# A change to a kernel

A Trainium2 kernel in Tile for eight cores. Each change is traced through the code before it is run; then its result is given, and at the end why.

## The inputs

From the reference program:

~~~python
D_MODEL = 2048
BATCH = 1
SEQ = 512
DEPTH = 1
CHUNK = 64
HEAD_DIM = 128
N_HEADS_SB = 8
N_HEADS_FOX = 8
W_SB = N_HEADS_SB * HEAD_DIM
W_FOX = N_HEADS_FOX * HEAD_DIM
MIX_WIDTH = W_SB + W_FOX
IN_COLS = 3 * W_SB + 3 * W_FOX + N_HEADS_FOX
D_FF = 4 * D_MODEL
Q_BLOCK = 128
EPS = 1e-6
kernel_name = "hybrid_stickbreaking_fox_block"
_drawn_inputs = setup_float32
def setup_float32(seed: int = 0) -> dict:
    key = jax.random.key(0)
    ks = jax.random.split(key, 12)
    f32 = jnp.float32
    x = jax.random.normal(ks[0], (BATCH, SEQ, D_MODEL), f32)
    g_attn = 1.0 + 0.05 * jax.random.normal(ks[1], (DEPTH, D_MODEL), f32)
    w_in = jax.random.normal(ks[2], (DEPTH, D_MODEL, IN_COLS), f32) * D_MODEL ** -0.5
    b_f = jax.random.uniform(ks[3], (DEPTH, N_HEADS_FOX), f32, 1.0, 4.0)
    g_out_sb = 1.0 + 0.05 * jax.random.normal(ks[4], (DEPTH, W_SB), f32)
    g_out_fox = 1.0 + 0.05 * jax.random.normal(ks[5], (DEPTH, W_FOX), f32)
    w_out = jax.random.normal(ks[6], (DEPTH, MIX_WIDTH, D_MODEL), f32) * MIX_WIDTH ** -0.5
    g_mlp = 1.0 + 0.05 * jax.random.normal(ks[7], (DEPTH, D_MODEL), f32)
    w_up = jax.random.normal(ks[8], (DEPTH, D_MODEL, D_FF), f32) * D_MODEL ** -0.5
    w_down = jax.random.normal(ks[9], (DEPTH, D_FF, D_MODEL), f32) * D_FF ** -0.5
    g_final = 1.0 + 0.05 * jax.random.normal(ks[10], (D_MODEL,), f32)
    return {"x": x, "g_attn": g_attn, "w_in": w_in, "b_f": b_f,
            "g_out_sb": g_out_sb, "g_out_fox": g_out_fox, "w_out": w_out,
            "g_mlp": g_mlp, "w_up": w_up, "w_down": w_down, "g_final": g_final}
def setup_float32(seed=0):
    import zlib
    import numpy as np
    out = dict(_drawn_inputs(seed))
    spreads = {}
    factors = {}
    for name, (base, spread) in spreads.items():
        noise = np.random.default_rng([zlib.crc32(name.encode()), seed]).standard_normal(out[name].shape)
        drawn = base * np.exp(spread * noise) if base else spread * noise
        out[name] = __import__('jax').numpy.asarray(drawn.astype(out[name].dtype))
    for name, factor in factors.items():
        out[name] = (out[name] * factor).astype(out[name].dtype)
    return out
def setup_inputs():
    return {k: jnp.asarray(v).astype(jnp.bfloat16) for k, v in setup_float32(0).items()}
~~~

## The kernel

This version passes the check below. Lines that stand in the diff are not repeated here, as marked.

~~~python
import numpy as np
from concourse import mybir, bass
BF = mybir.dt.bfloat16
F32 = mybir.dt.float32
ACT = mybir.ActivationFunctionType
OP = mybir.AluOpType
AX = mybir.AxisListType
EPS = 1e-6
SCALE = 128 ** -0.5
BIG = -1.0e30
def input_shard_spec():
    a = ("core_a", "core_b", "hbm")
    return {"w_up": (None, None, a), "w_down": (None, a, None)}
def kernel(tc, ins, outs):
    nc = tc.nc
    x, w_in, w_out = ins["x"], ins["w_in"], ins["w_out"]
    w_up, w_down = ins["w_up"], ins["w_down"]
# ... lines 18 to 27 stand in the diff
    with es:
        cp = es.enter_context(tc.sbuf_pool(name="cp", bufs=1))
        wp = es.enter_context(tc.sbuf_pool(name="wp", bufs=1))
        rp = es.enter_context(tc.sbuf_pool(name="rp", bufs=1))
        sp = es.enter_context(tc.sbuf_pool(name="sp", bufs=2))
        pp = es.enter_context(tc.psum_pool(name="pp", bufs=1))
        def ps(shape, dt=F32):
            return pp.tile(shape, dt, tag="mm", name="mm", bufs=3)
        def pz(shape, dt=F32):
            return pp.tile(shape, dt, tag="pz", name="pz", bufs=3)
        def pt_(shape, dt=F32):
            return pp.tile(shape, dt, tag="pt", name="pt", bufs=2)
        nc.scalar.preload_act_table_set("natural_log_exp_and_others")
        es.enter_context(tc.manual_schedule(engines={mybir.EngineType.PE,mybir.EngineType.DVE,mybir.EngineType.Activation}))
        early = tc.sbuf_pool(name="early", bufs=1)
        ep = early.__enter__()
        xt = []
        for i in range(4):
            xt.append(ep.tile([128, 2048], BF, name=f"x{i}"))
        def load_x(i):
            nc.sync.dma_start(out=xt[i][:], in_=x[0, i * 128:(i + 1) * 128, :])
        def load_w(dst, col, n=128):
            nc.sync.dma_start(
                out=dst,
                in_=w_in[0, :, bass.ds(sp_pid * n + col, n)].rearrange("(k p) c -> p k c", p=128))
        wq_s = ep.tile([128, 16, 128], BF, name="wq_s")
# ... lines 54 to 102 stand in the diff
        identf = cp.tile([128, 128], F32, name="identf")
        g.affine_select(out=identf[:], in_=onesf[:], pattern=[[-1, 128]], compare_op=OP.is_equal,
                        fill=0.0, base=0, channel_multiplier=1)
        epsb = cp.tile([128, 1], F32, name="epsb")
# ... lines 107 to 134 stand in the diff
        nc.vector.tensor_copy(gT[:], gp[:, 0:16])
        hT = [ep.tile([128, 16, 256], BF, name=f"hT{h}") for h in range(2)]
        def rstd_of(ss, n):
            lnv = sp.tile([128, 1], F32, tag="lnv", name="lnv", bufs=4)
            nc.scalar.activation(lnv[:], ss, ACT.Ln, bias=epsb[:], scale=1.0 / n)
            r = sp.tile([128, 1], F32, tag="rstd", name="rstd", bufs=4)
            nc.scalar.activation(r[:], lnv[:], ACT.Exp, scale=-0.5)
            return r
        rr = [None] * 4
        rb = cp.tile([128, 512], F32, name="rb")
        rbs = cp.tile([128, 512], F32, name="rbs")
        def norm_block(i):
            h, b = i // 2, i % 2
            for kq in range(2):
                tp = ps([128, 8, 128], BF)
                for k in range(8):
                    kk = kq * 8 + k
                    nc.tensor.transpose(tp[:, k, :], xt[i][:, kk * 128:(kk + 1) * 128], ident[:])
                nc.vector.tensor_tensor(
                    out=hT[h][:, kq * 8:(kq + 1) * 8, b * 128:(b + 1) * 128], in0=tp[:],
                    in1=gT[:, kq * 8:(kq + 1) * 8].unsqueeze(2).to_broadcast([128, 8, 128]), op=OP.mult)
            junk = sp.tile([128, 2048], BF, tag="part", name="part", bufs=2)
            ss = sp.tile([128, 1], F32, tag="ss", name="ss", bufs=4)
            nc.scalar.activation(junk[:], xt[i][:], ACT.Square, accum_out=ss[:])
            lnv = sp.tile([128, 1], F32, tag="lnv", name="lnv", bufs=4)
            nc.scalar.activation(lnv[:], ss[:], ACT.Ln, bias=epsb[:], scale=1.0 / 2048)
            r = cp.tile([128, 1], F32, name=f"rr{i}")
            nc.scalar.activation(r[:], lnv[:], ACT.Exp, scale=-0.5)
            rr[i] = r
        def norm_bcast(i):
            dg = sp.tile([128, 128], F32, tag="dg", name="dg")
            nc.vector.tensor_scalar(out=dg[:], in0=identf[:], scalar1=rr[i][:], scalar2=None, op0=OP.mult)
            p = pt_([128, 128])
# ... lines 168 to 178 stand in the diff
        kf = cp.tile([128, 512], BF, name="kf")
        vs = [cp.tile([128, 128], BF, name=f"vs{i}") for i in range(4)]
        vf = [cp.tile([128, 128], BF, name=f"vf{i}") for i in range(4)]
        fl = [cp.tile([128, 2], F32, name=f"fl{h}") for h in range(2)]
        def qkv_t(dst, w, h, sc, pre=None):
            p = ps([128, 256])
            for k in range(16):
                nc.tensor.matmul(p[:], lhsT=w[:, k, :], rhs=hT[h][:, k, :], start=(k == 0), stop=(k == 15))
            if pre is not None:
                for i in pre:
# ... lines 189 to 205 stand in the diff
            e = sp.tile([128, 2], F32, tag="g_e", name="g_e")
# ... lines 207 to 225 stand in the diff
            ss = sp.tile([128, 1], F32, tag="hss", name="hss", bufs=4)
            if rs is None:
                nc.scalar.activation(junk[:], o[:], ACT.Square, accum_out=ss[:])
            else:
                nc.scalar.activation(junk[:], o[:], ACT.Square, scale=rs[:], accum_out=ss[:])
            r = rstd_of(ss[:], 128.0)
            on = sp.tile([128, 128], BF, tag="on", name="on", bufs=4)
            if rs is None:
                nc.vector.tensor_scalar(out=on[:], in0=o[:], scalar1=r[:], scalar2=None, op0=OP.mult)
            else:
                nc.vector.tensor_scalar(out=on[:], in0=o[:], scalar1=r[:], scalar2=rs[:], op0=OP.mult, op1=OP.mult)
            yield
            tp = pt_([128, 128], BF)
            nc.tensor.transpose(tp[:], on[:], ident[:])
            nc.vector.tensor_scalar(out=mixT[i][:, head, :], in0=tp[:], scalar1=gT2[:, 16 + head:17 + head],
                                    scalar2=None, op0=OP.mult)
# ... lines 242 to 281 stand in the diff
                nc.scalar.activation(a[:], z[:], ACT.Exp)
                aT[jp] = a
            yield
            gens = []
            for b in range(2):
                i = 2 * h + b
                o = pt_([128, 128])
                for j in range(i + 1):
                    nc.tensor.matmul(o[:], lhsT=aT[j // 2][:, j % 2, b * 128:(b + 1) * 128], rhs=vs[j][:],
                                     start=(j == 0), stop=(j == i))
                gn = head_out(i, 0, o, None)
                next(gn)
                gens.append(gn)
            yield
            for gn in gens:
                fin_gen(gn)
        def fox(i):
# ... lines 299 to 315 stand in the diff
            for j in range(i + 1):
                nc.tensor.transpose(tp[:, j, :], p[:, j * 128:(j + 1) * 128], ident[:])
            pT = sp.tile([128, 4, 128], BF, tag="pT", name="pT")
            nc.vector.tensor_copy(pT[:, 0:i + 1, :], tp[:, 0:i + 1, :])
            yield
            o = pt_([128, 128])
            for j in range(i + 1):
                nc.tensor.matmul(o[:], lhsT=pT[:, j, :], rhs=vf[j][:], start=(j == 0), stop=(j == i))
            gn = head_out(i, 1, o, rs)
            next(gn)
            yield
            fin_gen(gn)
        def fin_gen(gn):
            for _ in gn:
# ... lines 330 to 337 stand in the diff
        def evac4(pt, banks):
            for c in range(4):
                if c % 2 == 0:
                    nc.scalar.activation(pt[:, c * 512:(c + 1) * 512], banks[c][:], ACT.Copy)
                else:
                    nc.vector.tensor_copy(pt[:, c * 512:(c + 1) * 512], banks[c][:])
        def outproj(cc, i):
            banks = []
            for c in range(4):
                p = ps([128, 512])
                for hd in range(2):
                    nc.tensor.matmul(p[:], lhsT=mixT[i][:, hd, :], rhs=wo[:, hd, c * 512:(c + 1) * 512],
                                     start=(hd == 0), stop=(hd == 1))
                banks.append(p)
# ... lines 352 to 394 stand in the diff
                for k in range(16):
                    nc.tensor.matmul(p[:], lhsT=wu[f // 2][:, k, (f % 2) * 128:(f % 2 + 1) * 128],
                                     rhs=hh[h][:, :, :, k, :], start=(k == 0), stop=(k == 15))
                r = sp.tile([128, 256], BF, tag="ur", name="ur", bufs=3)
                nc.scalar.activation(r[:], p[:], ACT.Relu)
                t = sp.tile([128, 256], BF, tag="u", name="u", bufs=12)
# ... lines 401 to 428 stand in the diff
                in_=fin[i][:])
# ... lines 430 to 512 stand in the diff
            u1 = []
            g1 = up(1, u1)
            e0, e1, e2, e3 = [final(cc, i, rcv2, fin) for i in range(4)]
# ... lines 516 to 527 stand in the diff
~~~

## The check

Each version is built for the chip and then run in the instruction-level simulator with its race detector on. The run must end, and the outputs must be finite and agree with the reference within bounds. A version can fail by a data race, a semaphore race, a deadlock, NaN or inf, wrong values, a read of memory that it has not written, or a refusal by the build. The simulator fills memory that was never written with NaN and refuses most reads of bytes that still belong to an earlier tile. Tile gives a tile its slot at its first write; tiles of one tag take their slots in the order in which the code first writes them, while other ready work may be reordered; a deadlock over slots is found when the kernel is built.

## Change 1, to the kernel above

~~~diff
--- before.py
+++ after.py
@@ -18,10 +18,9 @@
     out = outs[0]
     G8 = [list(range(8))]
     sp_pid = nc.sync.partition_id()
-    tab = np.zeros((128, 32), np.float32)
+    tab = np.zeros((128, 16), np.float32)
     for p in range(128):
         tab[p, p % 16] = 1.0
-        tab[p, 16 + p // 8] = 1.0
     tab_d = nc.inline_tensor(tab)
     from contextlib import ExitStack
     es = ExitStack()
@@ -54,49 +53,45 @@
         wk_s = ep.tile([128, 16, 128], BF, name="wk_s")
         wq_f = ep.tile([128, 16, 128], BF, name="wq_f")
         wk_f = ep.tile([128, 16, 128], BF, name="wk_f")
-        wv = ep.tile([128, 16, 257], BF, name="wv")
+        wvf = ep.tile([128, 16, 129], BF, name="wvf")
+        wvs = ep.tile([128, 16, 128], BF, name="wvs")
         load_x(0)
-        grow = cp.tile([34, 128], BF, name="grow")
+        grow = cp.tile([50, 128], BF, name="grow")
         nc.sync.dma_start(out=grow[0:16, :], in_=ins["g_attn"][0].rearrange("(k p) -> k p", p=128))
         load_x(1)
-        load_w(wq_s[:], 0)
+        load_w(wq_f[:], 3072)
         load_x(2)
         load_x(3)
-        load_w(wk_s[:], 1024)
+        load_w(wk_f[:], 4096)
         nc.sync.dma_start(out=grow[16:32, :], in_=ins["g_mlp"][0].rearrange("(k p) -> k p", p=128))
         nc.sync.dma_start(out=grow[32:33, :], in_=ins["g_out_sb"][0:1, bass.ds(sp_pid * 128, 128)])
         nc.sync.dma_start(out=grow[33:34, :], in_=ins["g_out_fox"][0:1, bass.ds(sp_pid * 128, 128)])
+        nc.sync.dma_start(out=grow[34:50, :], in_=ins["g_final"][:].rearrange("(k p) -> k p", p=128))
         bfr = cp.tile([128, 1], BF, name="bfr")
         nc.sync.dma_start(out=bfr[:], in_=ins["b_f"][0, bass.ds(sp_pid, 1)].partition_broadcast(128))
-        load_w(wq_f[:], 3072)
-        load_w(wk_f[:], 4096)
-        load_w(wv[:, :, 0:128], 2048)
-        load_w(wv[:, :, 128:256], 5120)
-        load_w(wv[:, :, 256:257], 6144, 1)
-        tabs = cp.tile([128, 32], F32, name="tabs")
+        load_w(wvf[:, :, 0:128], 5120)
+        load_w(wvf[:, :, 128:129], 6144, 1)
+        load_w(wq_s[:], 0)
+        load_w(wk_s[:], 1024)
+        load_w(wvs[:], 2048)
+        tabs = cp.tile([128, 16], F32, name="tabs")
         nc.sync.dma_start(out=tabs[:], in_=tab_d[:])
         wo = wp.tile([128, 2, 2048], BF, name="wo")
         nc.sync.dma_start(out=wo[:, 0, :], in_=w_out[0, bass.ds(sp_pid * 128, 128), :])
         nc.sync.dma_start(out=wo[:, 1, :], in_=w_out[0, bass.ds(sp_pid * 128 + 1024, 128), :])
-        xres = []
+        xr = cp.tile([64, 2048], BF, name="xr")
         for b in range(4):
-            t = cp.tile([128, 256], BF, name=f"xres{b}")
-            nc.sync.dma_start(out=t[:], in_=x[0, bass.ds(sp_pid * 16 + b * 128, 16), :]
-                              .rearrange("t (c d) -> (t c) d", c=8))
-            xres.append(t)
-        gfin = cp.tile([128, 256], BF, name="gfin")
-        nc.sync.dma_start(out=gfin[:], in_=ins["g_final"][:].rearrange("(c d) -> c d", c=8)
-                          .unsqueeze(0).to_broadcast([16, 8, 256]))
+            nc.sync.dma_start(out=xr[b * 16:(b + 1) * 16, :], in_=x[0, bass.ds(sp_pid * 16 + b * 128, 16), :])
         wu = []
         for c in range(4):
             t = wp.tile([128, 16, 256], BF, name=f"wu{c}")
             nc.sync.dma_start(out=t[:], in_=w_up[0, :, c * 256:(c + 1) * 256].rearrange("(k p) c -> p k c", p=128))
             wu.append(t)
         g = nc.gpsimd
-        ones = cp.tile([128, 512], BF, name="ones")
+        ones = cp.tile([128, 128], BF, name="ones")
         g.memset(ones[:], 1.0)
         ident = cp.tile([128, 128], BF, name="ident")
-        g.affine_select(out=ident[:], in_=ones[:, 0:128], pattern=[[-1, 128]], compare_op=OP.is_equal,
+        g.affine_select(out=ident[:], in_=ones[:], pattern=[[-1, 128]], compare_op=OP.is_equal,
                         fill=0.0, base=0, channel_multiplier=1)
         onesf = cp.tile([128, 128], F32, name="onesf")
         g.memset(onesf[:], 1.0)
@@ -107,28 +102,24 @@
         g.memset(epsb[:], EPS)
         zer = cp.tile([128, 512], BF, name="zer")
         g.memset(zer[:], 0.0)
-        nones = cp.tile([128, 512], BF, name="nones")
+        nones = cp.tile([128, 128], BF, name="nones")
         g.memset(nones[:], -1.0)
+        ntx = cp.tile([128, 128], BF, name="ntx")
+        g.affine_select(out=ntx[:], in_=nones[:], pattern=[[1, 128]], compare_op=OP.is_ge,
+                        fill=0.0, base=0, channel_multiplier=-1)
+        mq = cp.tile([128, 128], BF, name="mq")
+        g.affine_select(out=mq[:], in_=zer[:, 0:128], pattern=[[-1, 128]], compare_op=OP.is_ge,
+                        fill=BIG, base=0, channel_multiplier=1)
         negm = cp.tile([128, 2, 256], BF, name="negm")
         g.affine_select(out=negm[:], in_=zer[:].rearrange("p (a b) -> p a b", a=2), pattern=[[-128, 2], [1, 256]],
                         compare_op=OP.is_gt, fill=BIG, base=0, channel_multiplier=-1)
         ntri = cp.tile([128, 128], BF, name="ntri")
-        g.affine_select(out=ntri[:], in_=nones[:, 0:128], pattern=[[-1, 128]], compare_op=OP.is_ge,
+        g.affine_select(out=ntri[:], in_=nones[:], pattern=[[-1, 128]], compare_op=OP.is_ge,
                         fill=0.0, base=0, channel_multiplier=1)
-        ntx = cp.tile([128, 512], BF, name="ntx")
-        g.affine_select(out=ntx[:], in_=nones[:], pattern=[[1, 512]], compare_op=OP.is_ge,
-                        fill=0.0, base=0, channel_multiplier=-1)
-        mq = cp.tile([128, 128], BF, name="mq")
-        g.affine_select(out=mq[:], in_=zer[:, 0:128], pattern=[[-1, 128]], compare_op=OP.is_ge,
-                        fill=BIG, base=0, channel_multiplier=1)
-        sel = cp.tile([128, 8, 16, 8], BF, name="sel")
-        g.memset(sel[:], 0.0)
-        for c in range(8):
-            g.tensor_copy(sel[:, c, :, c], tabs[:, 0:16])
-        gsum = cp.tile([128, 16, 8], F32, name="gsum")
-        g.tensor_copy(gsum[:], tabs[:, 16:32].unsqueeze(2).to_broadcast([128, 16, 8]))
         bf32 = cp.tile([128, 1], F32, name="bf32")
         g.tensor_copy(bf32[:], bfr[:])
+        esel = cp.tile([128, 16], BF, name="esel")
+        g.tensor_copy(esel[:], tabs[:])
         gT = cp.tile([128, 16], F32, name="gT")
         gp = pt_([128, 64], BF)
         nc.tensor.transpose(gp[:, 0:16], grow[0:16, :], ident[0:16, 0:16])
@@ -168,11 +159,11 @@
             nc.tensor.matmul(p[:], lhsT=onesf[:], rhs=dg[:], start=True, stop=True)
             nc.vector.tensor_copy(rb[:, i * 128:(i + 1) * 128], p[:])
             nc.vector.tensor_scalar(out=rbs[:, i * 128:(i + 1) * 128], in0=p[:], scalar1=SCALE, scalar2=None, op0=OP.mult)
-        gT2 = cp.tile([128, 18], F32, name="gT2")
+        gT2 = cp.tile([128, 34], F32, name="gT2")
         def gains2():
             gp2 = pt_([128, 64], BF)
-            nc.tensor.transpose(gp2[:, 0:34], grow[:, :], ident[0:34, 0:34])
-            nc.vector.tensor_copy(gT2[:], gp2[:, 16:34])
+            nc.tensor.transpose(gp2[:, 0:50], grow[:, :], ident[0:50, 0:50])
+            nc.vector.tensor_copy(gT2[:], gp2[:, 16:50])
         qs = cp.tile([128, 512], BF, name="qs")
         ks = cp.tile([128, 512], BF, name="ks")
         qf = cp.tile([128, 512], BF, name="qf")
@@ -189,17 +180,21 @@
                     norm_bcast(i)
             nc.vector.tensor_tensor(out=dst[:, h * 256:(h + 1) * 256], in0=p[:],
                                     in1=(rbs if sc else rb)[:, h * 256:(h + 1) * 256], op=OP.mult)
-        def qkv_v(i):
+        def qkv_v(i, fox_side):
             h, b = i // 2, i % 2
-            p = ps([128, 257])
+            n = 129 if fox_side else 128
+            w = wvf if fox_side else wvs
+            p = ps([128, n])
             for k in range(16):
-                nc.tensor.matmul(p[:], lhsT=hT[h][:, k, b * 128:(b + 1) * 128], rhs=wv[:, k, :],
+                nc.tensor.matmul(p[:], lhsT=hT[h][:, k, b * 128:(b + 1) * 128], rhs=w[:, k, :],
                                  start=(k == 0), stop=(k == 15))
-            nc.vector.tensor_scalar(out=fl[h][:, b:b + 1], in0=p[:, 256:257], scalar1=rr[i][:], scalar2=bf32[:],
-                                    op0=OP.mult, op1=OP.add)
-            nc.vector.tensor_scalar(out=vs[i][:], in0=p[:, 0:128], scalar1=rr[i][:], scalar2=None, op0=OP.mult)
-            nc.scalar.activation(vf[i][:], p[:, 128:256], ACT.Copy, scale=rr[i][:])
-        lfb = {}
+            if fox_side:
+                nc.vector.tensor_scalar(out=fl[h][:, b:b + 1], in0=p[:, 128:129], scalar1=rr[i][:], scalar2=bf32[:],
+                                        op0=OP.mult, op1=OP.add)
+            nc.scalar.activation((vf if fox_side else vs)[i][:], p[:, 0:128], ACT.Copy, scale=rr[i][:])
+        lfs = []
+        dgh = cp.tile([128, 4, 128], BF, name="dgh")
+        dgl = cp.tile([128, 4, 128], BF, name="dgl")
         def gates(h):
             ab = sp.tile([128, 2], F32, tag="g_ab", name="g_ab")
             nc.scalar.activation(ab[:], fl[h][:], ACT.Abs)
@@ -207,19 +202,33 @@
             nc.scalar.activation(e[:], ab[:], ACT.Exp, scale=-1.0)
             l = sp.tile([128, 2], F32, tag="g_l", name="g_l")
             nc.scalar.activation(l[:], e[:], ACT.Ln, bias=1.0)
+            yield
             lf = sp.tile([128, 2], F32, tag="g_lf", name="g_lf")
             nc.vector.scalar_tensor_tensor(out=lf[:], in0=fl[h][:], scalar=0.0, in1=l[:], op0=OP.min, op1=OP.subtract)
-            hib = sp.tile([128, 2], BF, tag="g_hi", name="g_hi")
+            hib = cp.tile([128, 2], BF, name=f"lfh{h}")
             nc.vector.tensor_copy(hib[:], lf[:])
-            lo = sp.tile([128, 2], F32, tag="g_lo", name="g_lo")
-            nc.vector.tensor_tensor(out=lo[:], in0=lf[:], in1=hib[:], op=OP.subtract)
+            lob = cp.tile([128, 2], BF, name=f"lfl{h}")
+            nc.vector.tensor_tensor(out=lob[:], in0=lf[:], in1=hib[:], op=OP.subtract)
+            lfs.append((hib, lob))
+            yield
+            cps = pt_([128, 2])
             for b in range(2):
                 i = 2 * h + b
-                th = cp.tile([128, 128], BF, name=f"lfh{i}")
-                tl = cp.tile([128, 128], BF, name=f"lfl{i}")
-                nc.vector.tensor_scalar(out=th[:], in0=ones[:, 0:128], scalar1=lf[:, b:b + 1], scalar2=None, op0=OP.mult)
-                nc.vector.tensor_scalar(out=tl[:], in0=ones[:, 0:128], scalar1=lo[:, b:b + 1], scalar2=None, op0=OP.mult)
-                lfb[i] = (th, tl)
+                for j in range(i + 1):
+                    for t in range(2):
+                        nc.tensor.matmul(cps[:, b:b + 1], lhsT=(ntx if j == i else nones)[:],
+                                         rhs=lfs[j // 2][t][:, j % 2:j % 2 + 1], start=(b == 0 and j == 0 and t == 0),
+                                         stop=True, skip_group_check=True)
+            cs = sp.tile([128, 2], F32, tag="g_c", name="g_c")
+            nc.vector.tensor_copy(cs[:], cps[:])
+            chi = sp.tile([128, 2], BF, tag="g_chi", name="g_chi")
+            nc.vector.tensor_copy(chi[:], cs[:])
+            clo = sp.tile([128, 2], F32, tag="g_clo", name="g_clo")
+            nc.vector.tensor_tensor(out=clo[:], in0=cs[:], in1=chi[:], op=OP.subtract)
+            for b in range(2):
+                i = 2 * h + b
+                nc.vector.tensor_scalar(out=dgh[:, i, :], in0=ident[:], scalar1=cs[:, b:b + 1], scalar2=None, op0=OP.mult)
+                nc.vector.tensor_scalar(out=dgl[:, i, :], in0=ident[:], scalar1=clo[:, b:b + 1], scalar2=None, op0=OP.mult)
         mixT = [cp.tile([128, 2, 128], BF, name=f"mixT{i}") for i in range(4)]
         def head_out(i, head, o, rs):
             junk = sp.tile([128, 128], BF, tag="hj", name="hj")
@@ -242,40 +251,40 @@
         def sb(h):
             n2 = h + 1
             q = qs[:, h * 256:(h + 1) * 256]
-            zp, hi, lo = [], [], []
-            for jp in range(n2):
+            zp, hi, lo, abt = {}, {}, {}, {}
+            for jp in reversed(range(n2)):
                 z = pz([128, 2, 256])
-                nc.tensor.matmul(z[:], lhsT=ident[:],
-                                 rhs=(negm[:] if jp == h else zer[:].rearrange("p (a b) -> p a b", a=2)),
-                                 start=True, stop=True)
                 for jj in range(2):
                     j = 2 * jp + jj
-                    nc.tensor.matmul(z[:, jj, :], lhsT=ks[:, j * 128:(j + 1) * 128], rhs=q, start=False, stop=True,
+                    nc.tensor.matmul(z[:, jj, :], lhsT=ks[:, j * 128:(j + 1) * 128], rhs=q, start=(jj == 0), stop=True,
                                      skip_group_check=True)
-                zp.append(z)
+                if jp == h:
+                    nc.tensor.matmul(z[:], lhsT=ident[:], rhs=negm[:], start=False, stop=True, skip_group_check=True)
+                zp[jp] = z
             for jp in reversed(range(n2)):
-                z = zp[jp]
                 ab = sp.tile([128, 2, 256], F32, tag="ab", name="ab")
-                nc.scalar.activation(ab[:], z[:], ACT.Abs)
+                nc.scalar.activation(ab[:], zp[jp][:], ACT.Abs)
                 nc.scalar.activation(ab[:], ab[:], ACT.Exp, scale=-1.0)
                 nc.scalar.activation(ab[:], ab[:], ACT.Ln, bias=1.0)
+                abt[jp] = ab
+                yield
                 s = sp.tile([128, 2, 256], F32, tag="spl", name="spl")
-                nc.vector.scalar_tensor_tensor(out=s[:], in0=z[:], scalar=0.0, in1=ab[:], op0=OP.max, op1=OP.add)
+                nc.vector.scalar_tensor_tensor(out=s[:], in0=zp[jp][:], scalar=0.0, in1=ab[:], op0=OP.max, op1=OP.add)
                 th = sp.tile([128, 2, 256], BF, tag="sphi", name="sphi", bufs=3)
                 nc.vector.tensor_copy(th[:], s[:])
                 tl = sp.tile([128, 2, 256], BF, tag="splo", name="splo", bufs=3)
                 nc.vector.tensor_tensor(out=tl[:], in0=s[:], in1=th[:], op=OP.subtract)
-                hi.insert(0, th)
-                lo.insert(0, tl)
-            yield
-            aT = [None] * n2
+                hi[jp] = th
+                lo[jp] = tl
+            yield
+            aT = {}
             for jp in reversed(range(n2)):
                 z = zp[jp]
                 for jj in range(2):
                     j = 2 * jp + jj
                     seq = [(jq, t) for jq in range(j, 2 * n2) for t in (hi, lo)]
                     for n, (jq, t) in enumerate(seq):
-                        nc.tensor.matmul(z[:, jj, :], lhsT=(ntri[:] if jq == j else nones[:, 0:128]),
+                        nc.tensor.matmul(z[:, jj, :], lhsT=(ntri[:] if jq == j else nones[:]),
                                          rhs=t[jq // 2][:, jq % 2, :], start=False, stop=True,
                                          skip_group_check=True)
                 a = sp.tile([128, 2, 256], BF, tag="aT", name="aT", bufs=3)
@@ -299,17 +308,16 @@
             nk = (i + 1) * 128
             z = pz([128, 512])
             nc.tensor.matmul(z[:, 0:nk], lhsT=qf[:, i * 128:(i + 1) * 128], rhs=kf[:, 0:nk], start=True, stop=True)
-            for j in range(i + 1):
-                for t in range(2):
-                    nc.tensor.matmul(z[:, j * 128:nk], lhsT=lfb[j][t][:], rhs=ntx[:, 0:nk - j * 128],
-                                     start=False, stop=True, skip_group_check=True)
+            for d in (dgh, dgl):
+                nc.tensor.matmul(z[:, 0:nk], lhsT=ones[:], rhs=d[:, 0:i + 1, :], start=False, stop=True,
+                                 skip_group_check=True)
             nc.tensor.matmul(z[:, i * 128:nk], lhsT=ident[:], rhs=mq[:], start=False, stop=True, skip_group_check=True)
-            nm = sp.tile([128, 1], F32, tag="nm", name="nm")
+            nm = sp.tile([128, 1], F32, tag="nm", name="nm", bufs=4)
             nc.vector.tensor_reduce(out=nm[:], in_=z[:, 0:nk], axis=AX.X, op=OP.max, negate=True)
-            p = sp.tile([128, 512], BF, tag="pf", name="pf")
-            s = sp.tile([128, 1], F32, tag="psm", name="psm")
+            p = sp.tile([128, 512], BF, tag="pf", name="pf", bufs=3)
+            s = sp.tile([128, 1], F32, tag="psm", name="psm", bufs=4)
             nc.scalar.activation(p[:, 0:nk], z[:, 0:nk], ACT.Exp, bias=nm[:], accum_out=s[:])
-            rs = sp.tile([128, 1], F32, tag="prs", name="prs")
+            rs = sp.tile([128, 1], F32, tag="prs", name="prs", bufs=4)
             nc.vector.reciprocal(rs[:], s[:])
             yield
             tp = pt_([128, 4, 128], BF)
@@ -330,8 +338,8 @@
                 pass
         rcv = [rp.tile([128, 2048], BF, name=f"rcv{b}") for b in range(4)]
         hh = [rp.tile([128, 2, 8, 16, 16], BF, name=f"hh{h}") for h in range(2)]
-        x1 = [cp.tile([128, 256], F32, name=f"x1_{b}") for b in range(4)]
-        r2 = [cp.tile([128, 1], F32, name=f"r2_{b}") for b in range(4)]
+        wT = [cp.tile([128, 16, 16], F32, name=f"wT{b}") for b in range(4)]
+        ev2 = [cp.tile([128, 16], F32, name=f"ev2_{b}") for b in range(4)]
         def a2a(cc, sem, dst, src):
             inc = cc.remote_dma_broadcast_einops(dst[:], src[:], remote_sem=sem, rearrange="R (S t) f -> S (R t) f")
             cc.wait_inc(sem, inc, acquire=[dst[:]])
@@ -352,43 +360,42 @@
             pt = sp.tile([128, 2048], BF, tag="part", name="part", bufs=2)
             evac4(pt, banks)
             a2a(cc, cc.sems[i], rcv[i], pt)
-        def sum8(rc):
-            y = pz([128, 256])
-            for c in range(8):
-                nc.tensor.matmul(y[:], lhsT=sel[:, c, :, :], rhs=rc[:, c * 256:(c + 1) * 256], start=(c == 0), stop=(c == 7))
+        def sum8(rc, i=None):
+            y = pz([128, 16, 16])
+            if i is not None:
+                for k in range(16):
+                    nc.tensor.matmul(y[:, k, :], lhsT=xr[:, k * 128:(k + 1) * 128], rhs=ident[0:64, i * 16:(i + 1) * 16],
+                                     start=(k == 0), stop=True, skip_group_check=True)
+            for k in range(16):
+                nc.tensor.matmul(y[:, k, :], lhsT=rc[:, k * 128:(k + 1) * 128], rhs=esel[:],
+                                 start=(k == 0 and i is None), stop=True, skip_group_check=True)
             return y
-        def gsq(src):
-            junk = sp.tile([128, 256], BF, tag="j2", name="j2")
-            ss = sp.tile([128, 1], F32, tag="ss2", name="ss2")
-            nc.scalar.activation(junk[:], src, ACT.Square, accum_out=ss[:])
-            gs = pt_([128, 1])
-            nc.tensor.matmul(gs[:], lhsT=gsum[:].rearrange("p a b -> p (a b)"), rhs=ss[:], start=True, stop=True)
+        def colsum(sq):
+            gs = pt_([128, 16])
+            for k in range(16):
+                nc.tensor.matmul(gs[:], lhsT=ones[:], rhs=sq[:, k, :], start=(k == 0), stop=(k == 15))
             return gs
+        def bk(t):
+            return t[:].unsqueeze(1).to_broadcast([128, 16, 16])
+        def bt(t):
+            return t.unsqueeze(2).to_broadcast([128, 16, 16])
         def mid(cc, i):
             h, b = i // 2, i % 2
-            y = sum8(rcv[i])
-            nc.vector.tensor_tensor(out=x1[i][:], in0=y[:], in1=xres[i][:], op=OP.add)
-            xb = sp.tile([128, 256], BF, tag="xb", name="xb")
-            nc.vector.tensor_copy(xb[:], x1[i][:])
-            yield
-            tp = pt_([128, 2, 128], BF)
-            for hf in range(2):
-                nc.tensor.transpose(tp[:, hf, :], xb[:, hf * 128:(hf + 1) * 128], ident[:])
+            y = sum8(rcv[i], i)
             xs = sp.tile([128, 16, 16], BF, tag="xs", name="xs")
-            nc.vector.tensor_tensor(
-                out=xs[:].rearrange("p (c a) t -> p a t c", a=2),
-                in0=tp[:].rearrange("p a (t c) -> p a t c", c=8),
-                in1=gT2[:, 0:16].rearrange("p (c a) -> p a c", a=2).unsqueeze(2).to_broadcast([128, 2, 16, 8]),
-                op=OP.mult)
+            nc.vector.tensor_tensor(out=xs[:], in0=y[:], in1=bt(gT2[:, 0:16]), op=OP.mult)
             inc = cc.remote_dma_broadcast_einops(hh[h][:, b].rearrange("p r k t -> p r (k t)"),
                                                  xs[:].rearrange("p k t -> p (k t)"),
                                                  remote_sem=cc.sems[4 + i], repeat="R p f -> S p R f")
             cc.wait_inc(cc.sems[4 + i], inc, acquire=[hh[h][:, b].rearrange("p r k t -> p r (k t)")])
-            yield
-            gs = gsq(x1[i][:])
-            v = sp.tile([128, 1], F32, tag="v2", name="v2")
+            sq = sp.tile([128, 16, 16], BF, tag="sq", name="sq")
+            nc.scalar.activation(sq[:], y[:], ACT.Square)
+            yield
+            gs = colsum(sq)
+            v = sp.tile([128, 16], F32, tag="v2", name="v2")
             nc.vector.tensor_scalar(out=v[:], in0=gs[:], scalar1=1.0 / 2048, scalar2=EPS, op0=OP.mult, op1=OP.add)
-            nc.vector.reciprocal(r2[i][:], v[:])
+            nc.vector.tensor_tensor(out=wT[i][:], in0=y[:], in1=bk(v), op=OP.mult)
+            nc.vector.scalar_tensor_tensor(out=ev2[i][:], in0=v[:], scalar=EPS, in1=v[:], op0=OP.mult, op1=OP.mult)
         def up(h, u):
             for f in range(8):
                 p = ps([128, 256])
@@ -401,28 +408,50 @@
                 nc.vector.tensor_tensor(out=t[:], in0=r[:], in1=r[:], op=OP.mult)
                 u.append(t)
                 yield
-        def down(cc, i, u, rcv2):
+        def down(cc, i, u, rcv2, hook=None):
             b = i % 2
             banks = []
             for c in range(4):
                 p = ps([128, 512])
                 for f in range(8):
-                    nc.tensor.matmul(p[:], lhsT=u[f][:, b * 128:(b + 1) * 128], rhs=wd[f // 2][:, f % 2, c * 512:(c + 1) * 512],
+                    nc.tensor.matmul(p[:], lhsT=u[f][:, b * 128:(b + 1) * 128], rhs=wd[c][:, f, :],
                                      start=(f == 0), stop=(f == 7))
-                banks.append(p)
-            pt = sp.tile([128, 2048], BF, tag="part", name="part", bufs=2)
-            evac4(pt, banks)
+                if c == 0:
+                    pt = sp.tile([128, 2048], BF, tag="part", name="part", bufs=2)
+                if c % 2 == 0:
+                    nc.scalar.activation(pt[:, c * 512:(c + 1) * 512], p[:], ACT.Copy)
+                else:
+                    nc.vector.tensor_copy(pt[:, c * 512:(c + 1) * 512], p[:])
+                if hook is not None and c in hook:
+                    hook[c]()
             a2a(cc, cc.sems[i], rcv2[i], pt)
         def final(cc, i, rcv2, fin):
             y = sum8(rcv2[i])
-            xo = sp.tile([128, 256], F32, tag="xo", name="xo")
-            nc.vector.scalar_tensor_tensor(out=xo[:], in0=y[:], scalar=r2[i][:], in1=x1[i][:], op0=OP.mult, op1=OP.add)
-            yield
-            gs = gsq(xo[:])
-            r = rstd_of(gs[:], 2048.0)
-            fo = sp.tile([128, 256], BF, tag="fo", name="fo")
-            nc.vector.scalar_tensor_tensor(out=fo[:], in0=xo[:], scalar=r[:], in1=gfin[:], op0=OP.mult, op1=OP.mult)
-            inc = cc.remote_dma_broadcast_einops(fin[i][:], fo[:], remote_sem=cc.sems[4 + i], repeat="R p f -> S p R f")
+            s = sp.tile([128, 16, 16], F32, tag="xo", name="xo")
+            nc.vector.tensor_tensor(out=s[:], in0=y[:], in1=wT[i][:], op=OP.add)
+            sq = sp.tile([128, 16, 16], BF, tag="sq", name="sq")
+            nc.scalar.activation(sq[:], s[:], ACT.Square)
+            sg = sp.tile([128, 16, 16], F32, tag="sg", name="sg")
+            nc.vector.tensor_tensor(out=sg[:], in0=s[:], in1=bt(gT2[:, 18:34]), op=OP.mult)
+            yield
+            gs = colsum(sq)
+            m = sp.tile([128, 16], F32, tag="v2", name="v2")
+            nc.vector.scalar_tensor_tensor(out=m[:], in0=gs[:], scalar=1.0 / 2048, in1=ev2[i][:], op0=OP.mult, op1=OP.add)
+            nc.scalar.activation(m[:], m[:], ACT.Ln)
+            r = sp.tile([128, 16], F32, tag="r3", name="r3")
+            nc.scalar.activation(r[:], m[:], ACT.Exp, scale=-0.5)
+            ft = sp.tile([128, 2, 16, 8], BF, tag="ft", name="ft")
+            nc.vector.tensor_tensor(out=ft[:].rearrange("p a t c -> p c a t"),
+                                    in0=sg[:].rearrange("p (c a) t -> p c a t", a=2),
+                                    in1=r[:].unsqueeze(1).unsqueeze(1).to_broadcast([128, 8, 2, 16]), op=OP.mult)
+            yield
+            tp = pt_([128, 2, 128], BF)
+            for a in range(2):
+                nc.tensor.transpose(tp[:, a, :], ft[:, a, :, :].rearrange("p t c -> p (t c)"), ident[:])
+            fo = sp.tile([128, 2, 128], BF, tag="fo", name="fo")
+            nc.vector.tensor_copy(fo[:], tp[:])
+            inc = cc.remote_dma_broadcast_einops(fin[i][:], fo[:].rearrange("p a d -> p (a d)"),
+                                                 remote_sem=cc.sems[4 + i], repeat="R p f -> S p R f")
             cc.wait_inc(cc.sems[4 + i], inc, acquire=[fin[i][:]])
             nc.sync.dma_start(
                 out=out[0, i * 128:(i + 1) * 128, :].rearrange("(r t) (c d) -> (t c) r d", r=8, c=8),
@@ -430,83 +459,91 @@
         with tc.collective(replica_groups=G8, shared_outs=[t[:] for t in rcv] + [t[:] for t in hh], sems=8) as cc:
             norm_block(0)
             norm_block(1)
-            qkv_t(qs, wq_s, 0, 1, (0, 1))
+            qkv_t(qf, wq_f, 0, 1, (0, 1))
             norm_block(2)
             norm_block(3)
-            qkv_t(qs, wq_s, 1, 1, (2, 3))
             gains2()
+            qkv_t(kf, wk_f, 0, 0)
+            qkv_t(qf, wq_f, 1, 1, (2, 3))
+            qkv_v(0, 1)
+            qkv_v(1, 1)
+            ga = gates(0)
+            next(ga)
+            qkv_t(kf, wk_f, 1, 0)
+            next(ga)
+            qkv_v(2, 1)
+            qkv_v(3, 1)
+            gb = gates(1)
+            next(gb)
+            fin_gen(ga)
+            qkv_t(qs, wq_s, 0, 1)
+            next(gb)
+            f0, f1, f2, f3 = [fox(i) for i in range(4)]
+            next(f0)
+            next(f1)
             qkv_t(ks, wk_s, 0, 0)
+            fin_gen(gb)
             s0 = sb(0)
+            next(s0)
+            next(f0)
+            next(f1)
+            next(s0)
+            next(f2)
+            qkv_t(qs, wq_s, 1, 1)
+            next(f0)
+            next(f1)
+            next(s0)
+            fin_gen(f0)
+            fin_gen(f1)
             qkv_t(ks, wk_s, 1, 0)
-            next(s0)
             s1 = sb(1)
-            qkv_t(qf, wq_f, 0, 1)
+            next(s1)
+            next(f2)
+            qkv_v(0, 0)
+            qkv_v(1, 0)
             next(s1)
             next(s0)
-            qkv_t(qf, wq_f, 1, 1)
-            qkv_t(kf, wk_f, 0, 0)
+            next(f2)
             next(s1)
-            qkv_t(kf, wk_f, 1, 0)
-            qkv_v(0)
-            qkv_v(1)
-            gates(0)
-            next(s0)
-            f0, f1, f2, f3 = [fox(i) for i in range(4)]
-            qkv_v(2)
-            next(f0)
-            next(f1)
+            qkv_v(2, 0)
             fin_gen(s0)
-            qkv_v(3)
-            gates(1)
-            next(f0)
-            next(f1)
+            next(f3)
+            qkv_v(3, 0)
+            fin_gen(f2)
             next(s1)
-            next(f0)
-            next(f1)
-            next(f2)
             next(f3)
-            fin_gen(f0)
-            fin_gen(f1)
+            outproj(cc, 0)
+            next(f3)
+            next(s1)
+            outproj(cc, 1)
+            fin_gen(f3)
             fin_gen(s1)
-            outproj(cc, 0)
-            next(f2)
-            next(f3)
-            outproj(cc, 1)
-            next(f2)
-            next(f3)
             m0, m1, m2, m3 = [mid(cc, i) for i in range(4)]
             next(m0)
-            fin_gen(f2)
-            fin_gen(f3)
             outproj(cc, 2)
-            next(m0)
-            next(m1)
-            outproj(cc, 3)
             next(m1)
             fin_gen(m0)
+            outproj(cc, 3)
             fin_gen(m1)
+            early.__exit__(None, None, None)
+            lp = es.enter_context(tc.sbuf_pool(name="lp", bufs=1))
+            wd = [lp.tile([128, 8, 512], BF, name=f"wd{c}") for c in range(4)]
+            fin = [lp.tile([128, 8, 256], BF, name=f"fin{b}") for b in range(4)]
             u0 = []
             g0 = up(0, u0)
             next(g0)
             next(m2)
             next(g0)
-            next(m2)
+            fin_gen(m2)
             next(m3)
             next(g0)
-            next(m3)
-            fin_gen(m2)
-            next(g0)
             fin_gen(m3)
+            for c in range(4):
+                nc.vector.tensor_copy(wd[c][0:1, 0, 0:1], ident[0:1, 0:1])
+            for c in range(4):
+                nc.sync.dma_start(out=wd[c][:], in_=w_down[0, :, c * 512:(c + 1) * 512].rearrange("(k p) c -> p k c", p=128))
             fin_gen(g0)
-        early.__exit__(None, None, None)
-        lp = es.enter_context(tc.sbuf_pool(name="lp", bufs=1))
-        wd = []
-        for c in range(4):
-            t = lp.tile([128, 2, 2048], BF, name=f"wd{c}")
-            nc.sync.dma_start(out=t[:], in_=w_down[0, c * 256:(c + 1) * 256, :].rearrange("(k p) c -> p k c", p=128))
-            wd.append(t)
         rcv2 = rcv
-        fin = [lp.tile([128, 8, 256], BF, name=f"fin{b}") for b in range(4)]
         with tc.collective(replica_groups=G8, shared_outs=[t[:] for t in rcv2] + [t[:] for t in fin], sems=8) as cc:
             down(cc, 0, u0, rcv2)
             down(cc, 1, u0, rcv2)
@@ -516,12 +553,14 @@
             next(g1)
             next(e0)
             next(g1)
+            next(e0)
+            next(e1)
+            next(g1)
             fin_gen(e0)
             next(e1)
             next(g1)
             fin_gen(e1)
             fin_gen(g1)
             down(cc, 2, u1, rcv2)
-            down(cc, 3, u1, rcv2)
-            fin_gen(e2)
+            down(cc, 3, u1, rcv2, {1: lambda: next(e2), 2: lambda: next(e2), 3: lambda: fin_gen(e2)})
             fin_gen(e3)
~~~

### Trace

1. The diff in order.
 - `tab` shrinks to 16 columns.
 - `wv` splits into `wvf` (129 columns) and `wvs` (128). `grow` grows to 50 rows with `g_final` at 34:50. Loads are reordered, `xr` [64,2048] replaces `xres`, and `gfin` goes.
 - `ones`, `nones` and `ntx` shrink to 128 columns. `sel` and `gsum` go and `esel` comes.
 - `gT2` is 34 wide. `qkv_v` has two sides. `gates` becomes a generator that fills `dgh`/`dgl`.
 - `sb` starts z by `jj == 0` and yields more often. `fox` uses `dgh`/`dgl`.
 - `sum8` gives [feature, k, token]. `mid`, `down` and `final` are rewritten.
 - The schedule is reordered, and `early` exits inside the first collective.

2. Names. Are any removed ones still read? `lfb`, `sel`, `gsum`, `gfin`, `xres`, `x1` and `r2` appear only in removed printed lines. `rstd_of` still serves `head_out`. `zer` still feeds `mq` and `negm`.

3. Gains. `gp2[:, 0:50]` takes 50 bf16 columns (an even count) from 50 partitions with `ident[0:50, 0:50]`, inside a 64-wide tile. `gp2[:, 16:50]` is 34 columns. 0:16 is g_mlp, 16 and 17 are the head gains, and 18:34 is g_final, as `bt(gT2[:, 18:34])` reads it. All five row ranges of `grow` are loaded by DMA.

4. Gates. `ntx[s,t]` is -1 where t >= s, so `cps[:, b]` is minus the inclusive sum C. The start flag comes once, at b=0, j=0, t=0. Does column 1 then add to stale data? The Trainium skill says a first_mm matmul clears the bits of the whole 2 KiB bank over the written quadrants. Column 1's first matmul therefore overwrites and the next adds. For h=1, j=0..3 reads `lfs[0]` and `lfs[1]`. The second `next(ga)` appends the first pair, and the second `next(gb)` comes before `fin_gen(gb)`.

5. Fox. `ones` transposed times diag(cs) puts -C[t] in every row, which is what the removed loop summed. `dgh` is the bf16 of cs and `dgl` the remainder. f0 and f1 first run after `fin_gen(ga)`, which writes blocks 0 and 1. f2 runs after `fin_gen(gb)`. The 3-D rhs against a 2-D output has the form of `rhs=hh[h][:, :, :, k, :]` into `p[:]`, with equal counts.

6. Stick-breaking. z is 2*256*4 = 2048 bytes, one bank. jj=0 clears the bits and writes, jj=1 overwrites clear columns, and `negm` then adds to both. Later `start=False` sums find set bits. A masked z of -1e30 gives softplus 0 and weight 0, as before.

7. Yields. sb(0) has four yields; the schedule gives `next(s0)` four times, then `fin_gen`. sb(1) has two loop yields and three more; five `next(s1)` precede its `fin_gen`. Each fox has three, matched for f0 to f3. V sources: `qkv_v(0,0)` and `(1,0)` come before the fourth `next(s0)`, and `qkv_v(3,0)` before the fifth `next(s1)`. All fox values come much earlier. `outproj(i)` always follows both finishing generators of tile i.

8. Slots. Does any per-engine order make a cycle? pz has three: s1 holds two while f3 takes the third, whose last reader is issued in the same segment. In mid, y lives across a yield, but at most y0 and y1 are live. Every pt tile is consumed inside its segment. sphi/splo peak at one plus two of three. `on` peaks at three of four. `outproj` writes four mm tiles over three slots, but the ACT copy of bank 0 depends on nothing from the fourth group, so PE can wait for it.

9. `sum8`. For `mid`, k=0 of the xr loop clears the 1 KiB region's whole bank, k=1..15 overwrite clear columns, and the 16 rc matmuls add. For `final`, k=0 of rc clears. xr row b*16+t is token pid*16+b*128+t, and `ident[0:64, i*16:(i+1)*16]` picks tile i. rcv partitions are (R t), so `esel[p, p % 16]` sums the eight cores. In the suspect pair of K=64 and K=128 writes to one bank, the 64-row operand always starts at partition 0 and the 128-row one uses every row, so there are no disjoint row tiles to run side by side.

10. `mid` reads y from DVE (xs) and from ACT (Square) with no data edge between them. Two engines on one bank and quadrant collide even as reads. Tile serialises any same-bank pair of two engines within a tensor, which closes it. The same rule orders `qkv_v`'s DVE column and ACT copy. Each new DVE instruction has at most one PSUM tensor input: y with `bt`/`bk`, gs with `ev2`, y with `wT`.

11. Algebra. v = mean(x1²)+eps and s = y2 + x1·v, so the block result is s/v. Its norm is s·rsqrt(mean(s²)+eps·v²), and `ev2` is EPS·v·v. Squares kept in bf16 only add small independent rounding to a sum of 2048.

12. Output layout. `ft` is [a,t,c] with k = 2c+a. The 4-D operands [128,8,2,16] have three free dims, as the removed `xs` instruction had. The transposes give partition (t c) and free (a d), so feature c*256+a*128+d matches `"(r t) (c d) -> (t c) r d"`.

13. Space. Growth: xr 4096 against 2048+512 for xres and gfin, pf +1024, sq 1024, sg 2048, ft 1024. Removal: sel 2048, gsum 512, 2304 from the shortened constants, xb and j2 2048. The sum falls slightly. lp stays at 32768+16384 bytes.

14. Early exit. Could the `wd` DMAs land on hT or weights still in use? All readers of `early` tiles are traced before the exit. The DVE copies into `wd[c][0:1, 0, 0:1]` are the first writes and take the slots after release; the DMA then follows by a tracked write-after-write. `wd[c][:, f, :]` holds rows f*128+p, matching `u[f]`. How `tc.collective` treats a pool closed inside it is not printed.

15. Second collective. `final` has two yields. e0 and e1 get two nexts each before `fin_gen`; e2 gets its segments from hooks at c=1, 2, 3; e3 runs whole. Could e2's waits inside `down(3)` block the tile-3 send on every core? They need only down(2)'s sends and tile 2's broadcast, which every core issues before its own wait. The u tag (12 slots) recycles u0 after `down(1)`.

16. Weighing: no fault is found. The riskiest new access is the `wd` tiles over `early`'s bytes, whose slots the `nc.vector.tensor_copy(wd[c][0:1, 0, 0:1], ...)` lines claim after release. Next is the pair of reads of y on two engines, closed by Tile's bank tracking. The forecast is a pass.

Verdict before the run: it passes the check (chance of passing: 77 in 100).

### Result

The version passed the check.

## Why change 1 passed

A near version deadlocked:

~~~text
concourse.bass_interp.DeadlockException: Deadlock detected!
Tile prs_683 (needed by I-684, InstReciprocal from kernel.py::321) is waiting for a slot of tag 'prs' (without tag= or offset=, a tile's tag is its name) of pool 'sp' (bufs=2); all of that tag's slots are held by prs_593, prs_605.
If the tiles on a line above must be live at the same time, raise bufs= for their tag or give some of them another tag.
Core 0, ins I-702, InstTensorTensor from kernel.py::181 deadlocked waiting for instruction I-684, InstReciprocal from kernel.py::321 to start in instruction I-702
[cut]
~~~

From that version to this one:

~~~diff
--- before.py
+++ after.py
@@ -313,10 +313,10 @@
                                  skip_group_check=True)
             nc.tensor.matmul(z[:, i * 128:nk], lhsT=ident[:], rhs=mq[:], start=False, stop=True, skip_group_check=True)
-            nm = sp.tile([128, 1], F32, tag="nm", name="nm")
+            nm = sp.tile([128, 1], F32, tag="nm", name="nm", bufs=4)
             nc.vector.tensor_reduce(out=nm[:], in_=z[:, 0:nk], axis=AX.X, op=OP.max, negate=True)
-            p = sp.tile([128, 512], BF, tag="pf", name="pf")
-            s = sp.tile([128, 1], F32, tag="psm", name="psm")
+            p = sp.tile([128, 512], BF, tag="pf", name="pf", bufs=3)
+            s = sp.tile([128, 1], F32, tag="psm", name="psm", bufs=4)
             nc.scalar.activation(p[:, 0:nk], z[:, 0:nk], ACT.Exp, bias=nm[:], accum_out=s[:])
-            rs = sp.tile([128, 1], F32, tag="prs", name="prs")
+            rs = sp.tile([128, 1], F32, tag="prs", name="prs", bufs=4)
             nc.vector.reciprocal(rs[:], s[:])
             yield
~~~

The riskiest place is the lifetime of `rs` in `fox`. It is written by `nc.vector.reciprocal(rs[:], s[:])` in the first segment and last read in the third, where `head_out(i, 1, o, rs)` uses it as an activation scale and in the multiply that makes `on`.

The new schedule runs the first and second segments of `f0` and `f1`, then `next(f2)`, and only later, after `qkv_t(qs, wq_s, 1, 1)`, their third. Three `prs` tiles are therefore live at once. `prs` with `bufs=4` holds them; `f3` starts after `fin_gen(f0)` and `fin_gen(f1)`, so three is the peak.

With `bufs=2` the message shows it: prs_683, needed by I-684, waits while prs_593 and prs_605 (likely those of `f0` and `f1`) hold both slots. I-702, an InstTensorTensor (likely the multiply in `qkv_t`), waits for I-684 to start. The last readers of the held tiles, the `nc.vector` multiplies that make `on`, stand later in the vector order, which `tc.manual_schedule` covers.

The rule, from the message and the code: under a manual schedule, where the reader that frees a slot stands behind the waiting write on the same engine, or behind work that waits for that write, a tag needs as many slots as tiles live in the written order. `outproj` passes with four `mm` tiles over three slots because the ACT copy that frees the first slot waits for nothing behind the fourth group. In the earlier passing kernel the third segments of `f0` and `f1` came before `next(f2)`, so two slots sufficed. The other three raises in the differing lines are not shown to be needed.

The trace in hindsight. The forecast was right, but step 8, which decides slots, never counts `prs`, the tag whose count decides the near version.

Step 8 is false in "sphi/splo peak at one plus two of three": the third `next(s0)` issues the last reads of that tile before `sb(1)` starts, so the peak is two.

Step 13 is false in "The sum falls slightly": its listed items fall by 256 bytes, 6656 against 6912, but `ev2` (+240), `v2` (+120) and `r3` (+128) alone add 488, before padding. The omitted `dgh`/`dgl`, 2048 bytes, equal the removed `lfh`/`lfl` tiles.

The pass settles step 14's open doubt about closing the pool inside the collective, in the simulator. Step 10 rests on Tile's bank tracking; no chip run is shown.

To carry over. When a change interleaves generators differently under a manual schedule, list every tag written before a yield and read after it, and compare its peak live tiles in the new order with its `bufs`.
